# A change to a kernel

A Trainium2 kernel in Tile. Each change is traced through the code before it is run; then its result is given, and at the end why.

## The inputs

From the reference program:

~~~python
D_MODEL = 1024
BATCH = 1
SEQ = 512
DEPTH = 1
CHUNK = 64
CONV_CH = D_MODEL
CONV_WIDTH = 31
SG_WIDTH = D_MODEL
SG_HEADS = 8
SG_HEAD_DIM = SG_WIDTH // SG_HEADS
SG_BLOCK = 128
N_GROUPS = 4
EXPERTS_PER_GROUP = 8
N_EXPERTS = N_GROUPS * EXPERTS_PER_GROUP
TOP_K = 2
D_EXPERT = D_MODEL // 2
EXPERT_BLOCK = 256
IN_COLS = 2 * CONV_CH + 2 * SG_WIDTH + 2 * D_MODEL
EPS = 1e-6
N_HEADS_A = 8
HEAD_DIM_A = 64
N_IDX_HEADS = 16
IDX_DIM = 64
TOPK_MAX = 256
N_HEADS_B = 8
QK_NOPE_DIM = 64
QK_ROPE_DIM = 32
V_DIM_B = 64
Q_LORA = 384
KV_LORA = 256
D_MIX = N_HEADS_A * HEAD_DIM_A + N_HEADS_B * V_DIM_B
D_FF = 2816
ROPE_THETA = 10000.0
Q_BLOCK = 128
PROJ_SIZES = (
    N_HEADS_A * HEAD_DIM_A,
    HEAD_DIM_A,
    HEAD_DIM_A,
    N_IDX_HEADS * IDX_DIM,
    IDX_DIM,
    N_IDX_HEADS,
    Q_LORA,
    KV_LORA,
    QK_ROPE_DIM,
)
D_PROJ = sum(PROJ_SIZES)
_drawn_inputs = setup_inputs
def setup_inputs(seed=0):
    out = dict(first_inputs(seed))
    for name, value in second_inputs(seed + 1).items():
        if name != "x":
            out[name + "_2"] = value
    return out
def setup_inputs(seed=0):
    import zlib
    import numpy as np
    out = dict(_drawn_inputs(seed))
    spreads = {}
    factors = {'conv_ln_g': 2.897,
     'sg_ln_g': 3.708,
     'sg_ln_b': 3.307,
     'b_sg': 4.55,
     'b_router_group': 3.818,
     'b_router_expert': 4.312,
     'g_q_lat_2': 5.801,
     'g_kv_lat_2': 3.269,
     'g_ffn2_2': 3.158}
    for name, (base, spread) in spreads.items():
        noise = np.random.default_rng([zlib.crc32(name.encode()), seed]).standard_normal(out[name].shape)
        drawn = base * np.exp(spread * noise) if base else spread * noise
        out[name] = __import__('jax').numpy.asarray(drawn.astype(out[name].dtype))
    for name, factor in factors.items():
        out[name] = (out[name] * factor).astype(out[name].dtype)
    return out
~~~

## The kernel

This version passes the check below. Parts that the changes do not touch are left out, as marked.

~~~python
import math
from contextlib import ExitStack
import concourse.bass as bass
import concourse.tile as tile
from concourse import mybir
F32 = mybir.dt.float32
F32R = mybir.dt.float32r
I32 = mybir.dt.int32
AF = mybir.ActivationFunctionType
ALU = mybir.AluOpType
AX = mybir.AxisListType.X
DRAM = bass.MemoryType.DRAM
PSUM = bass.MemoryType.PSUM
T, D = 512, 1024
NT = T // 128
ND = D // 128
NE, NG, EG, DE = 32, 4, 8, 512
FF = 2816
NF = FF // 128
CW = 31
EPS = 1e-6
BIG = 1.0e30
TAKEN = -3.0e38
TOPK = 128
CONV_LATER = 2000
FFN_FIRST = 2
VLN_LATER = 150
LN_AT = (1, 4, 5)
OUT_AT = (2, 5, 8, 11)
MOE_LOADS, MOE_FIRST = 12, 16
MOE_MORE = {3: 20, 5: 24, 7: 26}
LAST = 2
EVERY = 1
AHEAD = 2
RAW = 2
SP_LAG = 4
EARLY = 100
NI, HA, HB = 16, 8, 8
IDX_SCALE = (NI * 64) ** -0.5
OOB = 1 << 20
VECS = [("norm_mix_g", 8), ("b_in", 48), ("conv_b", 8), ("conv_ln_g", 8), ("conv_ln_b", 8),
        ("b_conv_out", 8), ("b_sg_out", 8), ("b_out", 8), ("norm_ffn_g", 8), ("sg_ln_g", 8), ("sg_ln_b", 8), ("norm_final_g", 8),
        ("g_ffn1_2", 8), ("g_mix_2", 8), ("g_ffn2_2", 8), ("g_final_2", 8), ("g_q_lat_2", 3),
        ("g_kv_lat_2", 2), ("conv_w", 8 * CW)]
VOFF, _o = {}, 0
for _n, _w in VECS:
    VOFF[_n] = _o
    _o += _w
NV = _o
C_ID, C_U, C_IE, C_ID32, C_ID4, C_TOK, C_SLOT, NC_ = 0, 128, 256, 288, 320, 324, 328, 456
class Blocks:
    def __init__(self, tiles, n, w=512):
        self.tiles, self.n, self.w, self.per = tiles, n, w, 2048 // w
    def __getitem__(self, k):
        t, j = divmod(k, self.per)
        return self.tiles[t][:, j * self.w:(j + 1) * self.w]
class Stream:
    def __init__(self, net, items, loads, ahead):
        self.net, self.items, self.loads, self.ahead = net, items, loads, ahead
        self.raw, self.q, self.nl, self.ns, self.at = {}, [], 0, 0, 0
    def load(self, n):
        while self.nl < min(n, len(self.items)):
            key, fetch, _ = self.items[self.nl]
            if key not in self.raw:
                self.raw[key] = fetch()
            self.nl += 1
    def split(self, n):
        while self.ns < min(n, len(self.items)):
            self.load(self.ns + 1)
            key, _, view = self.items[self.ns]
            self.q.append(self.net.wtile(view(self.raw[key])))
            self.ns += 1
    def __next__(self):
        self.at += 1
        self.load(self.at + self.loads)
        self.split(self.at + self.ahead)
        return self.q.pop(0)
class Net:
    def __init__(self, tc, ctx, A, out):
        self.tc, self.nc, self.A, self.out, self.ctx = tc, tc.nc, A, out, ctx
        nc = self.nc
        ec = ctx.enter_context
        self.const = ec(tc.tile_pool(name="const", bufs=1))
        self.p8 = ec(tc.tile_pool(name="p8", bufs=16))
        self.p4 = ec(tc.tile_pool(name="p4", bufs=4))
        self.p2 = ec(tc.tile_pool(name="p2", bufs=5))
        self.wp = ec(tc.tile_pool(name="wp", bufs=3))
        self.sm = ec(tc.tile_pool(name="sm", bufs=2))
        self.pp = ec(tc.tile_pool(name="pp", bufs=8, space=PSUM))
        self.dr = ec(tc.tile_pool(name="dr", bufs=1, space=DRAM))
        c = self.const
        self.x = c.tile([128, ND, T], F32, name="x")
        self.vec = c.tile([128, NV], F32, name="vec")
        nc.scalar.dma_start(self.vec, A["vec"])
        self.cc = c.tile([128, NC_], F32, name="cc")
        nc.scalar.dma_start(self.cc, A["cc"])
        self.ident = self.cc[:, C_ID:C_ID + 128]
        self.ones = c.tile([128, 128], F32, name="ones")
        nc.vector.memset(self.ones, 1.0)
        self.table = self.dr.tile([T * NE, 4], I32, name="table")
        self.hrow = self.dr.tile([T, D], F32, name="hrow")
        self.yrow = self.dr.tile([2 * T, D], F32, name="yrow")
        self.pay = c.tile([128, NT, 2, 4], I32, name="pay")
        self.nsplit, self.every = 0, 1 << 30
        self.g12 = c.tile([128, ND], F32, name="g12")
        o1, o2 = VOFF["norm_final_g"], VOFF["g_ffn1_2"]
        nc.vector.tensor_tensor(self.g12, self.vec[:, o1:o1 + ND], self.vec[:, o2:o2 + ND], op=ALU.mult)
    def load_x(self):
        for k in range(ND):
            self.nc.sync.dma_start(self.x[:, k, :], self.A["x"][:, k, :])
    def v(self, name, k):
        o = VOFF[name] + k
        return self.vec[:, o:o + 1]
    def t8(self, shape, dt=F32):
        return self.p8.tile(shape, dt, name="t8", tag="t8")
    def t4(self, shape, dt=F32):
        return self.p4.tile(shape, dt, name="t4", tag="t4")
    def t2(self, n=512, dt=F32):
        return self.p2.tile([128, n], dt, name="t2", tag="t2")
    def s(self, name, shape, dt=F32, bufs=None):
        return self.sm.tile(shape, dt, name=name, tag=name, bufs=bufs)
    def keep(self, name, shape, dt=F32):
        return self.ph.tile(shape, dt, name=name, tag=name, bufs=1)
    def phase(self):
        return self.tc.tile_pool(name="ph", bufs=1)
    def ps(self):
        return self.pp.tile([128, 512], F32, name="ps", tag="ps")
    def blocks(self, n, dt=F32, w=512):
        return Blocks([self.t8([128, 2048], dt) for _ in range(-(-n * w // 2048))], n, w)
    def hilo(self, hi, lo, src):
        nc = self.nc
        nc.scalar.copy(hi, src)
        nc.vector.tensor_tensor(lo, src, hi.bitcast(F32), op=ALU.subtract)
    def half(self, hi, lo, src, g):
        a = self.nc.scalar.mul(hi, src, g)
        b = self.nc.vector.scalar_tensor_tensor(lo, src, g, hi.bitcast(F32), op0=ALU.mult, op1=ALU.subtract)
        return a, b
    def square(self, acc, src, first, scale=1.0):
        t = acc if first else self.t2()
        self.nc.scalar.activation(t, src, AF.Square, scale=scale)
        if not first:
            self.nc.vector.tensor_tensor(acc, acc, t, op=ALU.add)
    def wtile(self, view):
        shape = list(view.shape)
        wh = self.wp.tile(shape, F32R, name="wh", tag="wh")
        wl = self.wp.tile(shape, F32R, name="wl", tag="wl")
        self.nc.scalar.copy(wh, view)
        self.nsplit += 1
        eng = self.nc.gpsimd if self.nsplit % self.every == 0 else self.nc.vector
        eng.tensor_tensor(wl, view, wh.bitcast(F32), op=ALU.subtract)
        return wh, wl
    def stream(self, items, loads=4, ahead=2):
        return Stream(self, items, loads, ahead)
    def load8(self, src):
        def f():
            r = self.t8(list(src.shape))
            self.nc.sync.dma_start(r, src)
            return r
        return f
    def load4(self, src):
        def f():
            r = self.t4(list(src.shape))
            self.nc.sync.dma_start(r, src)
            return r
        return f
    def stat_items(self, name, src, ncol):
        return [((name, m // 2), self.load8(src[m // 2]),
                 (lambda r, h=m % 2: r[:, :, h * 128:h * 128 + 128])) for m in ncol]
    def mm3(self, acc, a, b, first, last):
        mm = self.nc.tensor.matmul
        mm(acc, a[1], b[0], start=first, stop=False)
        mm(acc, a[0], b[1], start=False, stop=False)
        mm(acc, a[0], b[0], start=False, stop=last)
# ... lines 174 to 186 left out
    def colsum(self, *sqs):
        p = self.ps()
        for n, sq in enumerate(sqs):
            for i in range(NT):
                self.nc.tensor.matmul(p[:, 2 * i:2 * i + 2], sq[:, i * 128:i * 128 + 128],
                                      self.ones[:, 0:2], start=n == 0 and i == 0, stop=n == len(sqs) - 1,
                                      skip_group_check=True)
        return p[:, 0:8].rearrange("p (a b) -> p a b", b=2)[:, :, 0]
    def rows(self, r):
        p = self.ps()
        for i in range(NT):
            self.nc.tensor.matmul(p[:, i * 128:i * 128 + 128],
                                  r[:, i:i + 1].to_broadcast([128, 128]), self.ident,
                                  start=True, stop=True)
        return p
    def bcast(self, r, nm):
        o = self.keep(nm, [128, 512])
        self.nc.scalar.copy(o, self.rows(r))
        return o
    def sumsq(self, blocks, n, scale=lambda k: 1.0):
        nc = self.nc
        acc = self.t2()
        for k in range(n):
            self.square(acc, blocks(k), k == 0, scale(k))
        return acc
    def rstd(self, accs, n, nm):
        nc = self.nc
        v = self.s("var", [128, NT])
        nc.vector.tensor_scalar(v, self.colsum(*accs), 1.0 / n, EPS, op0=ALU.mult, op1=ALU.add)
        return self.rsqrt(v, NT, nm)
    def halves(self, g):
        nc = self.nc
        xh, xl = self.blocks(ND, F32R), self.blocks(ND, F32R)
        for k in range(ND):
            self.half(xh[k], xl[k], self.x[:, k, :], g(k))
        return xh, xl
    def rms(self):
        return self.rstd([self.sumsq(lambda k: self.x[:, k, :], ND)], D, "rtok")
    def mixer(self):
        nc, A = self.nc, self.A
        mul, add, sub = ALU.mult, ALU.add, ALU.subtract
        w1 = A["w_in"]
        items = self.stat_items("w1", w1, range(16))
        for c in range(8, 12):
            for h in range(2):
                items.append((("w1", c), self.load8(w1[c]),
                              (lambda r, h=h: r[:, 4 * h:4 * h + 4, :])))
        items += self.stat_items("w1", w1, range(24, 48))
        for nm in ("w_sg_out", "w_conv_out", "w_out"):
# ... lines 236 to 239 left out
        st.load(4)
        g = lambda k: self.v("norm_mix_g", k)
        sq = self.t2()
        rh, rl = self.blocks(ND, F32R), self.blocks(ND, F32R)
        ws = [st.q.pop(0) for _ in range(2)]
        raw = [self.ps() for _ in range(2 * RAW)]
        for k in range(ND):
# ... lines 247 to 249 left out
            for (wh, wl), acc in zip(ws, raw):
                self.mm3(acc, (wh[:, k], wl[:, k]), (rh[k], rl[k]), k == 0, k == ND - 1)
        st.at += 2
        with self.tc.high_priority(offset=EARLY):
            rbc = self.bcast(self.rstd([sq], D, "rtok"), "rbc")
        for acc in raw[2:]:
            wh, wl = next(st)
            for k in range(ND):
                self.mm3(acc, (wh[:, k], wl[:, k]), (rh[k], rl[k]), k == 0, k == ND - 1)
        xh, xl = self.blocks(ND, F32R), self.blocks(ND, F32R)
        for k in range(ND):
            t = self.t2()
            nc.vector.scalar_tensor_tensor(t, self.x[:, k, :], g(k), rbc, op0=mul, op1=mul)
            self.hilo(xh[k], xl[k], t)
        def proj():
            if raw:
                t = self.t2()
                nc.vector.tensor_tensor(t, raw.pop(0), rbc, op=mul)
                return t
            wh, wl = next(st)
            acc = self.ps()
            for k in range(ND):
                self.mm3(acc, (wh[:, k], wl[:, k]), (xh[k], xl[k]), k == 0, k == ND - 1)
            return acc
        y = self.blocks(ND)
        sm = self.keep("ysum", [128, 512])
        for c in range(ND):
# ... lines 277 to 279 left out
            if c % 3 == 0:
                gps = self.t8([128, 3, 544])
                nc.gpsimd.memset(gps[:, :, 0:32], 0.0)
            gp = gps[:, c % 3, :]
# ... lines 284 to 286 left out
            with self.tc.high_priority(offset=-CONV_LATER):
                for j in range(CW):
                    w = self.v("conv_w", c * CW + j)
                    src = gp[:, 2 + j:2 + j + 512]
                    if j == 0:
                        nc.scalar.activation(y[c], src, AF.Identity, bias=self.v("conv_b", c), scale=w)
                    else:
                        nc.vector.scalar_tensor_tensor(y[c], src, w, y[c], op0=mul, op1=add)
                if c == 1:
                    nc.vector.tensor_tensor(sm, y[0], y[1], op=add)
                elif c > 1:
                    nc.vector.tensor_tensor(sm, sm, y[c], op=add)
        brow = self.t8([128, 2, 1024])
        nc.gpsimd.dma_start(brow[:, 0, :], A["b_v"].partition_broadcast(128))
        nc.gpsimd.dma_start(brow[:, 1, :], A["b_sg"].partition_broadcast(128))
        wsg = self.t8([128, 8, 128])
        nc.gpsimd.dma_start(wsg, A["w_sg"])
        nc.gpsimd.memset(wsg[64:128, :, 0:64], 0.0)
        v2 = [self.t8([128, 2, 1024]) for _ in range(2)]
        V = [v2[i // 2][:, i % 2, :] for i in range(NT)]
        for c in range(4):
# ... lines 308 to 320 left out
        with self.tc.high_priority(offset=-VLN_LATER):
# ... lines 322 to 333 left out
        def spatial(h):
            p = self.ps()
            for n in range(NT):
                nc.tensor.matmul(p[:, n * 128:n * 128 + 128], V[n][:, h * 128:h * 128 + 128],
                                 wsg[:, h, :], start=True, stop=True)
            t = self.t2()
            b = sgb[:, h:h + 1, :]
            nc.vector.scalar_tensor_tensor(t.rearrange("p (n q) -> p n q", q=128),
                                           p.rearrange("p (n q) -> p n q", q=128), self.v("sg_ln_g", h),
                                           b.to_broadcast([128, NT, 128]), op0=mul, op1=add)
            nc.vector.tensor_tensor(u[h], u[h], t, op=mul)
            self.hilo(sh[h], sl[h], u[h])
# ... lines 346 to 356 left out
        def proj2(rh, rl):
            wh, wl = next(st)
            acc = self.ps()
            for k in range(ND):
                self.mm3(acc, (wh[:, k], wl[:, k]), (rh[k], rl[k]), k == 0, k == ND - 1)
            return acc
# ... lines 363 to 415 left out
    def slots(self):
        nc = self.nc
        ini = self.t2(T * NE // 128 * 4, I32)
        ini4 = ini.rearrange("p (a c) -> p a c", c=4)
        nc.gpsimd.memset(ini4[:, :, 0:2], OOB)
        nc.gpsimd.memset(ini4[:, :, 2:4], 0)
        nc.gpsimd.dma_start(self.table.rearrange("(p a) c -> p (a c)", p=128), ini)
        tok = self.cc[:, C_TOK:C_TOK + NT].rearrange("p (i o) -> p i o", o=1)
        for j in range(2):
            nc.vector.tensor_copy(self.pay[:, :, j, 0:1], tok)
            nc.vector.tensor_scalar(self.pay[:, :, j, 1:2], tok, float(j * T), None, op0=ALU.add)
    def clear(self, j):
        if j == 0:
            self.zero = self.t4([128, D])
            self.nc.gpsimd.memset(self.zero, 0.0)
        self.tc.keep_in_program_order(self.nc.sync.dma_start(self.yrow[j * 128:j * 128 + 128, :], self.zero))
# ... lines 432 to 438 left out
        def step(k):
            nc.scalar.mul(hT[k], self.x[:, k, :], self.v("norm_ffn_g", k))
            self.square(acc, self.x[:, k, :], k == 0)
            for i in range(NT):
                nc.tensor.matmul(lg[:, i * W:i * W + W], hT[k][:, i * 128:i * 128 + 128], wr[:, k, :],
                                 start=k == 0 and i == 0, stop=k == ND - 1, skip_group_check=True)
        return step
    def weights(self, e, ws):
        items = []
        gv, uv, dv = (w.rearrange("(k p) f -> p k f", p=128) for w in ws)
        for kq in range(4):
            for nm, src in (("g", gv), ("u", uv)):
                h = kq // 2
                items.append(((nm, e, h), self.load8(src[:, 4 * h:4 * h + 4, :]),
                              (lambda r, q=kq % 2: r[:, 2 * q:2 * q + 2, :])))
        for k in range(4):
            items.append((("d", e, k // 2), self.load8(dv[:, 2 * (k // 2):2 * (k // 2) + 2, :]),
                          (lambda r, q=k % 2: r[:, q:q + 1, :])))
        return items[0:8], items[8:12]
    def moe_stream(self):
        A = self.A
        self.W3 = (A["w_gate"], A["w_up"], A["w_down"])
        wi = [self.weights(e, [w[e] for w in self.W3]) for e in range(NE)]
        items = list(wi[0][0])
        for e in range(NE):
            items += (wi[e + 1][0] if e + 1 < NE else []) + wi[e][1]
        self.mst = self.stream(items, loads=MOE_LOADS)
        self.mst.load(MOE_FIRST)
    def moe(self):
        nc, A, tc = self.nc, self.A, self.tc
        mul, add, sub = ALU.mult, ALU.add, ALU.subtract
        br = self.keep("br", [128, NG + NE])
        nc.gpsimd.dma_start(br, A["b_router"].partition_broadcast(128))
        W = NG + NE
# ... lines 473 to 482 left out
        L = self.keep("lg", [128, NT, W])
# ... lines 484 to 487 left out
        def small(nm, w, dt=F32):
            return self.keep(nm, [128, NT, w], dt)
        def col(off, w):
            return self.cc[:, off:off + w].rearrange("p (o w) -> p o w", o=1).to_broadcast([128, NT, w])
        def bc(t, w):
            return t.to_broadcast([128, NT, w])
        def red(nm, src, op):
            o = small(nm, 1)
            nc.vector.tensor_reduce(o, src, axis=AX, op=op)
            return o
        def first(nm, src, mx, w, desc):
            e = small(nm, w)
            nc.vector.tensor_tensor(e, src, bc(mx, w), op=ALU.is_equal)
            nc.vector.tensor_tensor(e, e, col(desc, w), op=mul)
            m = red(nm + "m", e, ALU.max)
            nc.vector.tensor_tensor(e, e, bc(m, w), op=ALU.is_equal)
            return e
        G, E = L[:, :, 0:NG], L[:, :, NG:W]
# ... lines 506 to 521 left out
        O = small("O", NE)
        nc.vector.tensor_tensor(O, o1, o2, op=add)
        P = small("P", NE)
# ... lines 525 to 527 left out
        rk = self.ps()
# ... lines 529 to 573 left out
        NR = T * NE
# ... lines 575 to 600 left out
        def gather(e):
            self.gather(xts[e % 4], tab[:, e, :])
# ... lines 603 to 607 left out
        for e in range(NE):
# ... lines 609 to 614 left out
            if e == NE - 2:
                ys = []
                for i in range(NT):
                    ya = self.t8([128, 2, D])
                    nc.gpsimd.dma_start(ya, yrow.rearrange("(j i p) d -> i p j d", j=2, p=128)[i])
                    ys.append(ya)
# ... lines 621 to 626 left out
            if e < NE - LAST:
                nc.gpsimd.indirect_dma_start(yrow, bass.IndirectOffsetOnAxis(ap=tab[:, e, 1:2], axis=0), y, None,
                                             bounds_check=2 * T - 1, oob_is_err=False)
            else:
                last.append(self.expert_rows(y, tab[:, e, :]))
        self.fst = self.ffn_stream(A["w1_gate"], A["w1_up"], A["w1_down"])
# ... lines 633 to 636 left out
        with tc.For_i(1, nr, 1) as b:
            with tc.For_i(0, NE, 1) as e:
                tb = self.keep("tabx", [128, 4], I32)
                nc.sync.dma_start(tb, trow[bass.ds(b * 128, 128), bass.ds(e * 4, 4)])
                ws = [w[bass.ds(e, 1)].rearrange("o k f -> (o k) f") for w in self.W3]
                st = self.stream(sum(self.weights(0, ws), []))
# ... lines 643 to 645 left out
    def add_rows(self, ys):
        nc = self.nc
        for i, ya in enumerate(ys):
            for h in range(2):
                p = self.ps()
                for k in range(4):
                    nc.tensor.transpose(p[:, k * 128:k * 128 + 128],
                                        ya[:, 0, (4 * h + k) * 128:(4 * h + k) * 128 + 128], self.ident)
                xs = self.x[:, 4 * h:4 * h + 4, i * 128:i * 128 + 128]
                nc.vector.tensor_tensor(xs, xs, p.rearrange("p (k t) -> p k t", t=128), op=ALU.add)
    def expert_rows(self, y, tab):
# ... lines 657 to 663 left out
        for i in range(NT):
            nc.vector.tensor_scalar(sel[:, i * 128:i * 128 + 128], self.cc[:, C_SLOT:C_SLOT + 128],
                                    off[:, i:i + 1], None, op0=ALU.is_equal)
        yT = self.t8([128, 2, D], F32R)
        self.hilo(yT[:, 0], yT[:, 1], y)
        return yT, sel
    def add_experts(self, ys):
        nc = self.nc
        n = 2 * len(ys)
        for k in range(ND):
            p = self.ps()
            for j in range(n):
                yT, sel = ys[j // 2]
                nc.tensor.matmul(p, yT[:, 1 - j % 2, k * 128:k * 128 + 128], sel, start=j == 0, stop=j == n - 1)
            nc.vector.tensor_tensor(self.x[:, k, :], self.x[:, k, :], p, op=ALU.add)
    def gather(self, xt, tab):
        self.nc.gpsimd.indirect_dma_start(xt, None, self.hrow, bass.IndirectOffsetOnAxis(ap=tab[:, 0:1], axis=0),
                                          bounds_check=T - 1, oob_is_err=False)
    def expert_x(self, xt):
        nc = self.nc
        xT = self.t8([128, 2, D], F32R)
        for h in range(2):
            p = self.ps()
            for k in range(4):
                nc.tensor.transpose(p[:, k * 128:k * 128 + 128],
                                    xt[:, (4 * h + k) * 128:(4 * h + k) * 128 + 128], self.ident)
            hs = slice(h * 512, h * 512 + 512)
            self.hilo(xT[:, 0, hs], xT[:, 1, hs], p)
        return xT
    def expert_up(self, st, xT, tab):
# ... lines 694 to 696 left out
        for kq in range(4):
            gw, uw = next(st), next(st)
            for acc, (wh, wl) in ((pg, gw), (pu, uw)):
                for q in range(2):
                    k = 2 * kq + q
                    ks = slice(k * 128, k * 128 + 128)
                    self.mm3(acc, (xT[:, 0, ks], xT[:, 1, ks]), (wh[:, q], wl[:, q]), k == 0, k == ND - 1)
        sg = self.t2()
        nc.scalar.activation(sg, pg, AF.Silu, scale=r)
        a = self.t2()
        self.tc.keep_in_program_order(
            nc.vector.scalar_tensor_tensor(a, pu, r, sg, op0=ALU.mult, op1=ALU.mult))
        return a
    def expert_tr(self, a):
        nc = self.nc
        p = self.ps()
        for k in range(4):
            nc.tensor.transpose(p[:, k * 128:k * 128 + 128], a[:, k * 128:k * 128 + 128], self.ident)
        aT = self.t4([128, 2, 512], F32R)
        self.hilo(aT[:, 0], aT[:, 1], p)
        return aT
    def expert_down(self, st, aT, tab):
        nc = self.nc
        tf = tab.bitcast(F32)
        py = [self.ps(), self.ps()]
        for k in range(4):
            wh, wl = next(st)
            ks = slice(k * 128, k * 128 + 128)
            for h in range(2):
                hs = slice(h * 512, h * 512 + 512)
                self.mm3(py[h], (aT[:, 0, ks], aT[:, 1, ks]), (wh[:, 0, hs], wl[:, 0, hs]), k == 0, k == 3)
        y = self.t4([128, D])
        for h in range(2):
            nc.scalar.mul(y[:, h * 512:h * 512 + 512], py[h], tf[:, 2:3])
        return y
    def rms2(self):
        nc = self.nc
        a1 = self.sumsq(lambda k: self.x[:, k, :], ND)
        a2 = self.sumsq(lambda k: self.x[:, k, :], ND, lambda k: self.v("norm_final_g", k))
        v = self.s("var", [128, NT])
        nc.vector.tensor_scalar(v, self.colsum(a1), 1.0 / D, EPS, op0=ALU.mult, op1=ALU.add)
# ... lines 738 to 745 left out
    def rms2_rows(self, rs):
        rbc = self.bcast(rs[1], "rbc")
        b1 = self.rows(rs[0])
        for k in range(ND):
            xk = self.x[:, k, :]
            self.nc.vector.scalar_tensor_tensor(xk, xk, self.v("norm_final_g", k), b1, op0=ALU.mult, op1=ALU.mult)
        return rbc
    KC = [(0, 8), (8, 8), (16, 6)]
    def ffn_stream(self, wg, wu, wd):
        items = []
        for m in range(NF):
            for nm, w in (("g", wg), ("u", wu)):
                items.append(((nm, m), self.load4(w[m]), (lambda r: r)))
        items += [(("d", m2, j), self.load8(wd[m2][:, k0:k0 + n, :]),
                   (lambda r, h=h: r[:, :, h * 128:h * 128 + 128]))
                  for m2 in range(4) for j, (k0, n) in enumerate(self.KC) for h in range(2)]
        return self.stream(items)
    def ffn(self, st, g, rms, rows):
        nc = self.nc
        mul, add = ALU.mult, ALU.add
# ... lines 766 to 768 left out
        for m in range(NF):
            pairs[m] = []
            for j in range(2):
                wh, wl = next(st)
                acc = self.ps()
                for k in range(ND):
                    self.mm3(acc, (wh[:, k], wl[:, k]), (xh[k], xl[k]), k == 0, k == ND - 1)
                pairs[m].append(acc)
            if m == 1:
                r = rms()
            if m == 2:
                rbc = rows(r)
            for q in (list(pairs) if rbc is not None else []):
                accs = pairs.pop(q)
                if q % 2 == 0:
                    ab.append(self.t8([128, 2, 2, 512], F32R))
                t = self.t2()
                nc.vector.tensor_tensor(t, accs[0], rbc, op=mul)
# ... lines 787 to 789 left out
                nc.vector.tensor_tensor(a, a, t, op=mul)
                self.hilo(ab[q // 2][:, 0, q % 2], ab[q // 2][:, 1, q % 2], a)
        for m2 in range(4):
            accs = [self.ps(), self.ps()]
            for k0, n in self.KC:
                for h in range(2):
                    wh, wl = next(st)
                    for k in range(n):
                        kk = k0 + k
                        t = ab[kk // 2]
                        self.mm3(accs[h], (wh[:, k], wl[:, k]), (t[:, 0, kk % 2], t[:, 1, kk % 2]),
                                 kk == 0, kk == NF - 1)
            for h in range(2):
                xm = self.x[:, 2 * m2 + h, :]
                nc.vector.scalar_tensor_tensor(xm, accs[h], 0.5, xm, op0=mul, op1=add)
    def rope_rows(self, acc, tab, n):
        nc = self.nc
        a, b = self.t2(), self.t2()
        nc.vector.tensor_tensor(a[0:n], acc[0:n], tab[0:n], op=ALU.mult)
        nc.vector.tensor_tensor(b[0:n], acc[n:2 * n], tab[n:2 * n], op=ALU.mult)
        return a, b
    def attention(self):
        nc, A = self.nc, self.A
        mul, add, sub = ALU.mult, ALU.add, ALU.subtract
        def tok_items(nm, w, c):
            return [((nm, c), self.load8(w[c]), (lambda r, h=h: r[:, 4 * h:4 * h + 4, :])) for h in range(2)]
        wf, wqi, wqa = A["w_f"], A["w_qi"], A["w_qa"]
        items = self.stat_items("wf", wf, [0])
# ... lines 818 to 820 left out
        for c in range(2):
            items += tok_items("qa", wqa, c)
        st = self.stream(items)
        self.every = EVERY
        st.split(2)
        xh, xl = self.halves(lambda k: self.v("g_mix_2", k))
        ct = self.t8([128, 4, 512])
        nc.scalar.dma_start(ct[:, 0:3], A["ct"])
        cb = self.keep("cb", [128, 512])
# ... lines 830 to 832 left out
        def proj():
            wh, wl = next(st)
            acc = self.ps()
            for k in range(ND):
                self.mm3(acc, (wh[:, k], wl[:, k]), (xh[k], xl[k]), k == 0, k == ND - 1)
            return acc
        def key(acc):
            a, b = self.rope_rows(acc, ktab, 64)
            r = self.t2()
            nc.vector.tensor_tensor(r[0:64], a[0:64], b[0:64], op=add)
            nc.vector.tensor_tensor(r[64:128], a[0:64], b[0:64], op=add)
            k = self.t4([128, 2, 512], F32R)
            self.hilo(k[:, 0], k[:, 1], r)
            return k
        def project(tiles, n):
            accs = {i: self.ps() for i in tiles}
            for h in range(2):
                wh, wl = next(st)
                for i in tiles:
                    tk = slice(i * 128, i * 128 + 128)
                    for k in range(4):
                        kk = 4 * h + k
                        self.mm3(accs[i][:, 0:n], (xh[kk][:, tk], xl[kk][:, tk]), (wh[:, k], wl[:, k]),
                                 kk == 0, kk == ND - 1)
            return accs
        def rotate(accs):
            m = len(accs)
            tp = [self.ps(), self.ps()]
            q = self.t8([128, 4, m * 128], F32R)
            for j, (i, acc) in enumerate(accs.items()):
                t = self.t2()
                a, b = t[:, 0:256], t[:, 256:512]
                def tab(o):
                    return t3[:, i, 32 * o:32 * o + 32].rearrange("p (o d) -> p o d", o=1)
                c8 = "p (h d) -> p h d"
                c4 = "p (h s d) -> p h s d"
                nc.vector.tensor_tensor(a.rearrange(c8, d=32), acc[:, 0:256].rearrange(c8, d=32),
                                        tab(0).to_broadcast([128, 8, 32]), op=mul)
                a4 = acc[:, 0:256].rearrange(c4, s=2, d=32)
                b4 = b.rearrange(c4, s=2, d=32)
                nc.vector.tensor_tensor(b4[:, :, 0, :], a4[:, :, 1, :], tab(1).to_broadcast([128, 4, 32]), op=mul)
                nc.vector.tensor_tensor(b4[:, :, 1, :], a4[:, :, 0, :], tab(2).to_broadcast([128, 4, 32]), op=mul)
                nc.vector.tensor_tensor(a, a, b, op=add)
                for p in range(2):
                    nc.tensor.transpose(tp[p][:, j * 128:j * 128 + 128], a[:, p * 128:p * 128 + 128], self.ident)
            A, B = slice(0, 64), slice(64, 128)
            for p in range(2):
                for h, (r, o) in enumerate(((A, B), (B, A))):
                    self.hilo(q[r, 2 * p + h], q[o, 2 * p + h], tp[p][r, 0:m * 128])
            return q
        def dots(p, q, h, js, k, e):
            mm = nc.tensor.matmul
            mm(p, q[:, h, js], k[:, 1, 0:e], start=True, stop=False)
            mm(p, q[:, h, js], k[:, 0, 0:e], start=False, stop=True)
        acc = proj()
        later = range(1, NT)
        accs = {0: project(later, 260)}
        rt = self.rms()
        rbc = self.rows(rt)
        ktab, qtab, krt, rkb = (ct[:, j] for j in range(4))
        nc.vector.tensor_tensor(ktab, ktab, rbc, op=mul)
        nc.vector.tensor_tensor(krt, krt, rbc, op=mul)
        for i in range(NT):
            nc.scalar.mul(t3[:, i, :], t3[:, i, :], rt[:, i:i + 1])
        rti = self.keep("rti", [128, NT])
        nc.vector.tensor_scalar(rti, rt, IDX_SCALE, None, op0=mul)
        ki = key(acc)
        wb = self.keep("wb", [128, NT, NI])
        sc = self.t8([128, NT - 1, 512])
        qi = {}
        def rotate_qi(c):
            for i in later:
                nc.scalar.mul(wb[:, i, 4 * c:4 * c + 4], accs[c][i][:, 256:260], rti[:, i:i + 1])
            qi[c] = rotate(accs.pop(c))
        def score_qi(c):
            q = qi.pop(c)
            for h in range(4):
                for i in later:
                    e = 128 * (i + 1)
                    p = self.ps()
                    js = slice((i - 1) * 128, i * 128)
                    dots(p[:, 0:e], q, h, js, ki, e)
                    t = self.t2()
                    nc.scalar.activation(t[:, 0:e], p[:, 0:e], AF.Relu)
                    hh = 4 * c + h
                    prior = cb[:, 512 - e:512] if hh == 0 else sc[:, i - 1, 0:e]
                    nc.vector.scalar_tensor_tensor(sc[:, i - 1, 0:e], t[:, 0:e], wb[:, i, hh:hh + 1], prior,
                                                   op0=mul, op1=add)
        accs[1] = project(later, 260)
        rotate_qi(0)
        accs[2] = project(later, 260)
        rotate_qi(1)
        score_qi(0)
        accs[3] = project(later, 260)
        rotate_qi(2)
        score_qi(1)
        kacc = proj()
        rotate_qi(3)
        score_qi(2)
        ka = key(kacc)
        acc = proj()
        score_qi(3)
        a, b = self.rope_rows(acc, krt, 32)
        nc.vector.tensor_tensor(a[64:128], acc[64:128], krt[64:128], op=mul)
        pe = krt[0:32]
        nc.vector.tensor_tensor(pe, a[0:32], b[0:32], op=add)
        peh, pel = ct[0:32, 0], pe
        nc.scalar.copy(peh.bitcast(F32R), pe)
        nc.vector.tensor_tensor(pel, pe, peh, op=sub)
        def latent(n, gname):
            both = self.blocks(2 * n, F32R) if n == 2 else None
            lh, ll = ([both[0], both[1]], [both[2], both[3]]) if both else (self.blocks(n, F32R), self.blocks(n, F32R))
            ss = self.t2()
            for m in range(n):
                acc = proj()
                g = self.v(gname, m)
                nc.scalar.mul(lh[m], acc, g)
                nc.vector.scalar_tensor_tensor(ll[m], acc, g, lh[m].bitcast(F32), op0=mul, op1=sub)
                if m == 0:
                    nc.scalar.activation(ss, acc, AF.Square)
                else:
                    t = self.t2()
                    nc.scalar.activation(t, acc, AF.Square)
                    nc.vector.tensor_tensor(ss, ss, t, op=add)
            return lh, ll, ss
        def latent_rstd(ss, n, gname):
            v = self.s("var", [128, NT])
            nc.vector.tensor_scalar(v, self.colsum(ss), 1.0 / (128 * n), None, op0=mul)
            nc.vector.tensor_tensor(v, v, rt, op=mul)
            nc.vector.tensor_tensor(v, v, rt, op=mul)
            nc.vector.tensor_scalar(v, v, EPS, None, op0=add)
            r = self.rsqrt(v, NT, "rl" + gname)
            nc.vector.tensor_tensor(r, r, rt, op=mul)
            return r
        lqh, lql, sq = latent(3, "g_q_lat_2")
        Va = self.keep("Va", [128, NT, 64])
        tp = self.ps()
        for i in range(NT):
            nc.tensor.transpose(tp[:, i * 64:i * 64 + 64], a[64:128, i * 128:i * 128 + 128],
                                self.ident[64:128, 64:128])
        nc.scalar.copy(Va.rearrange("p i d -> p (i d)"), tp[:, 0:NT * 64])
        lkh, lkl, sk = latent(2, "g_kv_lat_2")
        rq = latent_rstd(sq, 3, "g_q_lat_2")
        accs[0] = project(range(NT), 256)
        rk = latent_rstd(sk, 2, "g_kv_lat_2")
        nc.vector.tensor_tensor(qtab, qtab, self.rows(rq), op=mul)
        accs[1] = project(range(NT), 256)
        nc.scalar.copy(rkb, self.rows(rk))
        qa = [rotate(accs.pop(c)) for c in range(2)]
        uv = self.t4([128, 2, 512])
        nc.sync.dma_start(uv, A["w_uv"])
        uvh, uvl = self.wtile(uv)
        Vm = self.t8([128, NT, 512])
        for i in range(NT):
            tk = slice(i * 128, i * 128 + 128)
            acc = self.ps()
            for k in range(2):
                self.mm3(acc, (lkh[k][:, tk], lkl[k][:, tk]), (uvh[:, k], uvl[:, k]), k == 0, k == 1)
            nc.scalar.mul(Vm[:, i, :], acc, rk[:, i:i + 1])
        items = []
        for c in range(4):
            items += [(("uk", c), self.load4(A["w_uk"][c]), (lambda r: r))]
            items += [(("uq", c), self.load4(A["w_uq"][c]), (lambda r, h=h: r[:, :, h * 128:h * 128 + 128]))
                      for h in range(2)]
        st2 = self.stream(items)
        mh, ml = {}, {}
        def mix_tile(j):
            if j in mh:
                return mh[j], ml[j]
            t = self.t8([128, 2, 2, 512], F32R)
            for q in range(2):
                mh[j + q], ml[j + q] = t[:, 0, q], t[:, 1, q]
            return mh[j], ml[j]
        kn = {}
        def mla_head(h):
            if h % 2 == 0:
                wh, wl = next(st2)
                acc = self.ps()
                for k in range(2):
                    self.mm3(acc, (wh[:, k], wl[:, k]), (lkh[k], lkl[k]), k == 0, k == 1)
                kn[0] = self.t2()
                nc.vector.tensor_tensor(kn[0], acc, rkb, op=mul)
            qk = self.t8([128, 4, 512], F32R)
            self.hilo(qk[0:64, 2], qk[0:64, 3], kn[0][64 * (h % 2):64 * (h % 2) + 64])
            nc.scalar.copy(qk[64:96, 2], peh)
            nc.scalar.copy(qk[64:96, 3], pel)
            wh, wl = next(st2)
            acc = self.ps()
            for k in range(3):
                self.mm3(acc, (wh[:, k], wl[:, k]), (lqh[k], lql[k]), k == 0, k == 2)
            a, b = self.t2(), self.t2()
            nc.vector.tensor_tensor(a[0:96], acc[0:96], qtab[0:96], op=mul)
            nc.vector.tensor_tensor(b[64:96], acc[96:128], qtab[96:128], op=mul)
            nc.vector.tensor_tensor(a[64:96], a[64:96], b[64:96], op=add)
            self.hilo(qk[0:96, 0], qk[0:96, 1], a[0:96])
            def score(p, i):
                tk = slice(i * 128, i * 128 + 128)
                e = 128 * (i + 1)
                self.mm3(p, (qk[0:96, 0, tk], qk[0:96, 1, tk]), (qk[0:96, 2, 0:e], qk[0:96, 3, 0:e]), True, True)
            return score, lambda s: Vm[:, s, h * 64:h * 64 + 64]
        def choose(r):
            for i in later:
                w = sc[:, i - 1, 0:128 * (i + 1)]
                m8 = self.s("m8_%d" % i, [128, 8])
                nc.vector.max(m8, w)
                nc.vector.match_replace(w, m8, w, TAKEN)
        def dsa_head(h):
            def score(p, i):
                dots(p, qa[h // 4], h % 4, slice(i * 128, i * 128 + 128), ka, 128 * (i + 1))
            return score, lambda s: Va[:, s, :]
        mla = dict(make=mla_head, bias=lambda i: cb[:, 384 - 128 * i:512], scale=96 ** -0.5,
                   out=lambda c: mix_tile(4 + c), copy=nc.scalar.copy)
        dsa = dict(make=dsa_head, bias=lambda i: cb[:, 384:512] if i == 0 else sc[:, i - 1, 0:128 * (i + 1)],
                   scale=64 ** -0.5, out=mix_tile, copy=nc.vector.tensor_copy)
        wo = A["w_o2"]
        ks = ((4, 5, 6, 7), (0, 1, 2, 3))
        items = [(("wo", c, j), self.load4(wo[c][:, ks[j][0]:ks[j][0] + 4, :]), (lambda r: r))
                 for j in range(2) for c in range(4)]
        st3 = self.stream(items)
        def project_out(j, cs):
            ws = [next(st3) for c in cs]
            accs = [self.ps() for m in range(2 * len(cs))]
            for n, k in enumerate(ks[j]):
                for m, acc in enumerate(accs):
                    (wh, wl), o = ws[m // 2], slice(m % 2 * 128, m % 2 * 128 + 128)
                    self.mm3(acc, (wh[:, n, o], wl[:, n, o]), (mh[k], ml[k]), n == 0, n == 3)
            for m, acc in enumerate(accs):
                xm = self.x[:, 2 * cs[0] + m, :]
                nc.vector.tensor_tensor(xm, acc, xm, op=add)
        self.every = 1 << 30
        self.heads(mla)
        for r in range(TOPK // 8):
            choose(r)
            if r in OUT_AT:
                project_out(0, [OUT_AT.index(r)])
        for i in later:
            w = sc[:, i - 1, 0:128 * (i + 1)]
            nc.vector.tensor_scalar(w, w, TAKEN, -BIG, op0=ALU.not_equal, op1=mul)
        self.heads(dsa)
        project_out(1, (0, 1))
        project_out(1, (2, 3))
    PO = [0, 128, 384, 768]
    SO = [0, 512, 896, 1152]
    def head_scores(self, score, bias, scale, rs):
# ... lines 1077 to 1079 left out
        P = self.t8([128, 1280])
# ... lines 1081 to 1083 left out
        def part(i):
            return P[:, self.PO[i]:self.PO[i] + 128 * (i + 1)]
        for i in range(NT):
# ... lines 1087 to 1089 left out
            nc.vector.tensor_tensor_reduce(part(i), p, bias(i), 1.0, -3.0e38, op0=ALU.add,
                                           op1=ALU.max, accum_out=mx[:, i:i + 1])
        nc.vector.tensor_scalar(nm, mx, -scale, None, op0=ALU.mult)
        for i in range(NT):
            nc.scalar.activation(part(i), part(i), AF.Exp, bias=nm[:, i:i + 1], scale=scale,
                                 accum_out=su[:, i:i + 1])
        nc.vector.reciprocal(rs, su)
        return P
    def head_transpose(self, P, copy):
        nc = self.nc
        tb = [self.ps() for _ in range(3)]
        tw = [(0, 0), (1, 0), (2, 0), (1, 384)]
        for s in range(NT):
            b, o = tw[s]
            for i in range(s, NT):
                nc.tensor.transpose(tb[b][:, o + (i - s) * 128:o + (i - s) * 128 + 128],
                                    P[:, self.PO[i] + s * 128:self.PO[i] + s * 128 + 128], self.ident)
        copy(P[:, 0:512], tb[0])
        nc.scalar.copy(P[:, 512:896], tb[1][:, 0:384])
        nc.scalar.copy(P[:, 896:1152], tb[2][:, 0:256])
        nc.scalar.copy(P[:, 1152:1280], tb[1][:, 384:512])
    def pair_values(self, PT, V, rs, oh, ol):
        acc = self.ps()
        r = self.ps()
        for s in range(NT):
            for h in range(2):
                self.nc.tensor.matmul(acc[64 * h:64 * h + 64, s * 128:512], V[h](s),
                                      PT[h][:, self.SO[s]:self.SO[s] + 512 - s * 128],
                                      start=s == 0, stop=s == NT - 1, skip_group_check=True)
        for i in range(NT):
            for h in range(2):
                self.nc.tensor.matmul(r[64 * h:64 * h + 64, i * 128:i * 128 + 128],
                                      rs[:, h, i:i + 1].to_broadcast([128, 64]), self.ident,
                                      start=True, stop=True)
        o = self.t2()
        self.nc.scalar.copy(o, r)
        self.nc.vector.tensor_tensor(o, acc, o, op=ALU.mult)
        self.hilo(oh, ol, o)
    def heads(self, kind, lag=2):
        P, V, S, R = {}, {}, {}, {}
        for h in range(-1, 8 + lag):
            if h + 1 < 8:
                S[h + 1], V[h + 1] = kind["make"](h + 1)
            if 0 <= h < 8:
                if h % 2 == 0:
                    R[h // 2] = self.s("rsu", [128, 2, NT], bufs=3)
                P[h] = self.head_scores(S[h], kind["bias"], kind["scale"], R[h // 2][:, h % 2, :])
            g = h - lag
            if g >= 0:
                self.head_transpose(P[g], kind["copy"])
                if g % 2 == 1:
                    self.pair_values([P[g - 1], P[g]], [V[g - 1], V[g]], R[g // 2], *kind["out"](g // 2))
    def finish(self):
        nc = self.nc
        last = self.t2()
        accs = [self.sumsq(lambda k: self.x[:, k, :], ND - 1), last]
        self.square(last, self.x[:, ND - 1, :], True)
        rbc = self.rows(self.rstd(accs, D, "rtok"))
        for k in range(ND):
            o = self.t2()
            nc.vector.scalar_tensor_tensor(o, self.x[:, k, :], self.v("g_final_2", k), rbc,
                                           op0=ALU.mult, op1=ALU.mult)
            nc.sync.dma_start(self.out[k * 128:k * 128 + 128, :], o)
    def dump(self):
        for k in range(ND):
            self.nc.sync.dma_start(self.out[k * 128:k * 128 + 128, :], self.x[:, k, :])
def layout(inputs):
    import numpy as np
    g = {k: np.asarray(v) for k, v in inputs.items()}
    g = {k: (v[0] if k not in ("norm_final_g", "g_final_2") else v) for k, v in g.items()}
    def chunks(w, n):
        K, M = w.shape
        return np.ascontiguousarray(w.reshape(K // 128, 128, M // n, n).transpose(2, 1, 0, 3))
    def cols(v):
        return v.reshape(-1, 128).T
    A = {}
    A["x"] = np.ascontiguousarray(g["x"].T.reshape(ND, 128, T).transpose(1, 0, 2))
    vec = [(g[n].reshape(CW, ND, 128).transpose(2, 1, 0).reshape(128, -1) if n == "conv_w" else cols(g[n]))
           for n, _ in VECS]
    A["vec"] = np.ascontiguousarray(np.concatenate(vec, axis=1))
# ... lines 1170 to 1186 left out
        A[n] = chunks(g[n], 256)
# ... lines 1188 to 1195 left out
    w = g["w_in_2"]
    qa, ka, va, qi, ki, wi, cq, ckv, kr = np.split(w, np.cumsum([512, 64, 64, 1024, 64, 16, 384, 256]), axis=1)
    def swap(m):
        h = m.shape[1] // 2
        return np.concatenate([m[:, h:], m[:, :h]], axis=1)
    A["w_f"] = chunks(np.concatenate([ki, swap(ki), ka, swap(ka), kr, swap(kr), va, cq, ckv], axis=1), 256)
    A["w_qi"] = chunks(np.concatenate([m for j in range(4) for m in
                                       (qi[:, 256 * j:256 * j + 256], wi[:, 4 * j:4 * j + 4])], axis=1), 260)
    A["w_qa"] = chunks(qa, 256)
    uq = g["w_uq_2"].reshape(384, HB, 96)
    A["w_uq"] = chunks(np.concatenate([m for h in range(HB) for m in
                                       (uq[:, h], swap(uq[:, h, 64:]))], axis=1), 256)
    ukv = g["w_ukv_2"].reshape(256, HB, 128)
    A["w_uk"] = chunks(ukv[:, :, 0:64].reshape(256, 512), 128)
    A["w_uv"] = chunks(ukv[:, :, 64:128].reshape(256, 512), 512)[0]
    A["w_o2"] = chunks(g["w_out_2"], 256)
    pos = np.arange(T, dtype=np.float32)
    def rope(dim):
        inv = np.float32(10000.0) ** (-np.arange(0, dim, 2, dtype=np.float32) / np.float32(dim))
        ang = pos[:, None] * inv[None, :]
        return np.cos(ang), np.sin(ang)
# ... lines 1217 to 1228 left out
def program(tc, ctx, A, out):
    n = Net(tc, ctx, A, out)
    def ffn2():
        n.ffn(n.ffn_stream(A["w2_gate"], A["w2_up"], A["w2_down"]), lambda k: n.v("g_ffn2_2", k),
              n.rms, lambda r: n.bcast(r, "rbc"))
    def ffn1():
        n.ffn(n.fst, lambda k: n.g12[:, k:k + 1], n.rms2, n.rms2_rows)
    for f in (n.mixer, n.moe, ffn1, n.attention, ffn2, n.finish):
        with n.phase() as n.ph:
            f()
def kernel(**inputs):
# ... lines 1240 to 1244 left out
    A = {k[3:]: nc.dram_tensor(k, v.shape, mybir.dt.from_np(v.dtype), kind="ExternalInput").ap()
         for k, v in arrays.items()}
    out = nc.dram_tensor("out_0", (D, T), F32, kind="ExternalOutput").ap()
# ... lines 1248 to 1252 left out
~~~

## The check

Each version is built for the chip and then run in the instruction-level simulator with its race detector on. The run must end, and the outputs must be finite and agree with the reference within bounds. A version can fail by a data race, a semaphore race, a deadlock, NaN or inf, wrong values, a read of memory that it has not written, or a refusal by the build. The simulator fills memory that was never written with NaN and refuses most reads of bytes that still belong to an earlier tile. Tile gives a tile its slot at its first write; tiles of one tag take their slots in the order in which the code first writes them, while other ready work may be reordered; a deadlock over slots is found when the kernel is built.

## Change 1, to the kernel above

~~~diff
--- before.py
+++ after.py
@@ -31,6 +31,7 @@
 MOE_MORE = {3: 20, 5: 24, 7: 26}
 LAST = 2
 EVERY = 1
+MLA_ACT = 1
 AHEAD = 2
 RAW = 2
 SP_LAG = 4
@@ -978,17 +979,6 @@
         nc.vector.tensor_tensor(qtab, qtab, self.rows(rq), op=mul)
         accs[1] = project(range(NT), 256)
         nc.scalar.copy(rkb, self.rows(rk))
-        qa = [rotate(accs.pop(c)) for c in range(2)]
-        uv = self.t4([128, 2, 512])
-        nc.sync.dma_start(uv, A["w_uv"])
-        uvh, uvl = self.wtile(uv)
-        Vm = self.t8([128, NT, 512])
-        for i in range(NT):
-            tk = slice(i * 128, i * 128 + 128)
-            acc = self.ps()
-            for k in range(2):
-                self.mm3(acc, (lkh[k][:, tk], lkl[k][:, tk]), (uvh[:, k], uvl[:, k]), k == 0, k == 1)
-            nc.scalar.mul(Vm[:, i, :], acc, rk[:, i:i + 1])
         items = []
         for c in range(4):
             items += [(("uk", c), self.load4(A["w_uk"][c]), (lambda r: r))]
@@ -1004,6 +994,10 @@
                 mh[j + q], ml[j + q] = t[:, 0, q], t[:, 1, q]
             return mh[j], ml[j]
         kn = {}
+        kk2 = self.t8([128, 2, 2, 512], F32R)
+        for b in range(2):
+            nc.scalar.copy(kk2[64:96, b, 0], peh)
+            nc.scalar.copy(kk2[64:96, b, 1], pel)
         def mla_head(h):
             if h % 2 == 0:
                 wh, wl = next(st2)
@@ -1012,10 +1006,9 @@
                     self.mm3(acc, (wh[:, k], wl[:, k]), (lkh[k], lkl[k]), k == 0, k == 1)
                 kn[0] = self.t2()
                 nc.vector.tensor_tensor(kn[0], acc, rkb, op=mul)
-            qk = self.t8([128, 4, 512], F32R)
-            self.hilo(qk[0:64, 2], qk[0:64, 3], kn[0][64 * (h % 2):64 * (h % 2) + 64])
-            nc.scalar.copy(qk[64:96, 2], peh)
-            nc.scalar.copy(qk[64:96, 3], pel)
+            qk = self.t4([128, 2, 512], F32R)
+            kb = kk2[:, h % 2]
+            self.hilo(kb[0:64, 0], kb[0:64, 1], kn[0][64 * (h % 2):64 * (h % 2) + 64])
             wh, wl = next(st2)
             acc = self.ps()
             for k in range(3):
@@ -1028,8 +1021,20 @@
             def score(p, i):
                 tk = slice(i * 128, i * 128 + 128)
                 e = 128 * (i + 1)
-                self.mm3(p, (qk[0:96, 0, tk], qk[0:96, 1, tk]), (qk[0:96, 2, 0:e], qk[0:96, 3, 0:e]), True, True)
+                self.mm3(p, (qk[0:96, 0, tk], qk[0:96, 1, tk]), (kb[0:96, 0, 0:e], kb[0:96, 1, 0:e]), True, True)
             return score, lambda s: Vm[:, s, h * 64:h * 64 + 64]
+        made = [mla_head(0)]
+        qa = [rotate(accs.pop(c)) for c in range(2)]
+        uv = self.t4([128, 2, 512])
+        nc.sync.dma_start(uv, A["w_uv"])
+        uvh, uvl = self.wtile(uv)
+        Vm = self.t8([128, NT, 512])
+        for i in range(NT):
+            tk = slice(i * 128, i * 128 + 128)
+            acc = self.ps()
+            for k in range(2):
+                self.mm3(acc, (lkh[k][:, tk], lkl[k][:, tk]), (uvh[:, k], uvl[:, k]), k == 0, k == 1)
+            nc.scalar.mul(Vm[:, i, :], acc, rk[:, i:i + 1])
         def choose(r):
             for i in later:
                 w = sc[:, i - 1, 0:128 * (i + 1)]
@@ -1041,9 +1046,10 @@
                 dots(p, qa[h // 4], h % 4, slice(i * 128, i * 128 + 128), ka, 128 * (i + 1))
             return score, lambda s: Va[:, s, :]
         mla = dict(make=mla_head, bias=lambda i: cb[:, 384 - 128 * i:512], scale=96 ** -0.5,
-                   out=lambda c: mix_tile(4 + c), copy=nc.scalar.copy)
+                   out=lambda c: mix_tile(4 + c), copy=nc.scalar.copy if MLA_ACT else nc.vector.tensor_copy,
+                   made=made)
         dsa = dict(make=dsa_head, bias=lambda i: cb[:, 384:512] if i == 0 else sc[:, i - 1, 0:128 * (i + 1)],
-                   scale=64 ** -0.5, out=mix_tile, copy=nc.vector.tensor_copy)
+                   scale=64 ** -0.5, out=mix_tile, copy=nc.vector.tensor_copy, made=[])
         wo = A["w_o2"]
         ks = ((4, 5, 6, 7), (0, 1, 2, 3))
         items = [(("wo", c, j), self.load4(wo[c][:, ks[j][0]:ks[j][0] + 4, :]), (lambda r: r))
@@ -1129,7 +1135,7 @@
         P, V, S, R = {}, {}, {}, {}
         for h in range(-1, 8 + lag):
             if h + 1 < 8:
-                S[h + 1], V[h + 1] = kind["make"](h + 1)
+                S[h + 1], V[h + 1] = kind["made"].pop() if kind["made"] else kind["make"](h + 1)
             if 0 <= h < 8:
                 if h % 2 == 0:
                     R[h // 2] = self.s("rsu", [128, 2, NT], bufs=3)
~~~

### Trace

1. The diff, hunk by hunk.
 - Constants: `MLA_ACT = 1` is added.
 - The block `qa = [rotate(...)]`, `uv`, `uvh, uvl`, `Vm` and its loop is removed from its place after `nc.scalar.copy(rkb, self.rows(rk))`.
 - `kk2`, a t8 tile of [128,2,2,512] F32R, is added, with four ScalarE copies of `peh`/`pel` into partitions 64:96.
 - In `mla_head`, `qk` moves from t8 [128,4,512] to t4 [128,2,512]. The key halves go to `kb = kk2[:, h % 2]`.
 - `score` reads `kb`. Then `made = [mla_head(0)]` is followed by the moved block. Tags touched by the new order: ps, t2, t4, t8, wh, wl.
 - The `mla` and `dsa` dicts gain `made`, and `copy` is chosen by `MLA_ACT`.
 - `heads` takes `kind["made"].pop()` if the list is non-empty.

2. `MLA_ACT` and `made`. `nc.scalar.copy if MLA_ACT` gives the same copy as before. At h = -1 `heads(mla)` pops the pair for head 0; afterwards the list is empty and `make(1)` to `make(7)` run. `dsa` has an empty list, so it makes all eight heads. `Vm` in the returned lambda is read only in `pair_values`, after its assignment. Names and counts are right.

3. `kk2`. Is every byte written before `score` reads `kb[0:96]`? Partitions 64:96 are filled for b = 0 and 1, halves 0 and 1, at full width 512. Partitions 0:64 come from `self.hilo(kb[0:64, 0], kb[0:64, 1], ...)`. All 96 are covered, and the tile is F32R as the matmul operand was. `peh` and `pel` are written earlier by the `pe` lines. `make(2)` overwrites `kk2[:, 0]` after `score(0)` was traced at h = 0, while `score(1)` uses `kk2[:, 1]`. `kb` is local to each call, so head 1's closure keeps index 1. The data is right.

4. t4, four slots. Order of first writes: `ki`, `ka`, then at the first `next(st2)` `load(5)` gives uk0, uq0, uk1, uq1, then qk0, then `uv`. `ka` stays for the dsa heads. uq1 needs uk0's slot, freed by the split of item 0; qk0 takes uq0's, as `split(3)` splits items 0, 1, 2; `uv` takes uk1's after `split(4)`. Then `make(1)` loads uk2 into `uv`'s slot and writes qk1 when qk0 or uq1 is freed. `score(0)` does not need qk1, so it can run first. In `make(2)` the split of item 5 frees uq1 for uq2, and qk2 takes uk2's slot. In `make(3)` uk3 takes qk1's, and qk3 waits on `score(2)`, which does not need it. Taken alone, this tag has no cycle.

5. wh/wl, three slots each. The order is items 0, 1, 2, 3, uv, 4, 5. Item 3 replaces item 0 after the `kn[0]` matmuls and uv replaces item 1 after head 0's query matmuls. Each slot's reader comes earlier in the code. This tag alone adds no wait on a later tile.

6. PSUM at the new point. Tag ps has `bufs=8`, one bank a tile. `accs = {i: self.ps() for i in tiles}` with `range(NT)` takes four for `accs[0]` and four for `accs[1]`. `rows(rq)` lies between them and is released by the `qtab` multiply. The colsum for `rk` is also between and is released by its `tensor_scalar`. After `accs[1]` is first written, all eight banks are held by the two groups. Their only readers are the vector operations of `rotate`.

7. The next ps tile is `p` in `nc.scalar.copy(rkb, self.rows(rk))`, the ninth. Who frees a bank for it? Only `rotate(accs[0])`: `nc.vector.tensor_tensor(a..., acc[:, 0:256]..., tab(0)...)` and the two lines reading `a4`. Before the change this was possible although traced later. `t = self.t2()` was the next t2 tile in order, and those operations need only `acc` and `t3`. Tile j = 0 could go into a t2 slot, free `accs[0][0]`, and let `rows(rk)` run. More banks followed for `tp`.

8. Now the same question with the change. t2 first writes after the latent sums are, in code order: `kn[0]`, then `a` and `b` of `mla_head(0)`, and only then `t` of `rotate`. All share tag "t2" in `p2`, and tiles of one tag are first written in code order. So `rotate`'s first write cannot precede that of `kn[0]`.

9. `kn[0]` is written by `nc.vector.tensor_tensor(kn[0], acc, rkb, op=mul)`. It needs `rkb`, which needs `rows(rk)`. It also needs `acc`, the tenth ps tile in order, behind `rows(rk)`. The circle:
 - `rows(rk)` needs a bank from `accs[0]` or `accs[1]`;
 - a bank is freed only by `rotate`'s vector reads, the first of which writes `t`;
 - `t` is ordered after `kn[0]`, `a` and `b`;
 - `kn[0]` needs `rkb`, hence `rows(rk)`.

10. Can a way out be found? Five t2 slots do not help, because the block is order and not space. `rows(rk)` cannot move ahead of `accs[1]`, since its first write comes after those four in tag ps. The second and third `rotate` reads write `b`, a slice of the same `t`, and are traced after the first. `wb` and the other users of `accs` concern the index projections and are done with. No other reader of `accs[0]` or `accs[1]` is printed, and `rotate`, `project`, `rows` and `mla_head` are printed whole. The Trainium skill's PSUM page gives 8 banks per partition of 512 fp32 values each, so no spare bank exists for a ninth full-width tile.

11. t8, briefly. Nine long-lived tiles remain during the mla heads (`ct`, `sc`, two query latents, one key latent, two `qa`, `Vm`, `kk2`), plus P tiles and two mix tiles. The per-head `qk` tiles are gone from this tag, so the load falls. The lines of `head_scores` that are left out do not bear on step 9.

12. Weighing. The data paths of `kk2`, `kb` and `made` are right, and tags t4, wh/wl and t8 close. The fault is the position of `mla_head(0)` between `accs[1]` and `rotate`. With all eight banks held, it puts three t2 tiles ahead of the only operations that free a bank, and the first of them needs the ninth bank. This holds on every schedule that keeps tag order, so the build should find a deadlock over slots before any value is computed.

Verdict before the run: it deadlocks (chance of passing: 5 in 100).

### Result

The version deadlocked.

~~~text
DeadlockException: Deadlock detected!
Tile ps_13164 (needed by I-13165, InstMatmult from kernel.py::199) is waiting for a slot of tag 'ps' (without tag= or offset=, a tile's tag is its name) of pool 'pp' (bufs=8); all of that tag's slots are held by ps_12929, ps_12930, ps_12931, ps_12932, ps_13064, ps_13065, ps_13066, ps_13067.
Tile wh_13207 (needed by I-13209, InstTensorCopy from kernel.py::148) is waiting for a slot of tag 'wh' (without tag= or offset=, a tile's tag is its name) of pool 'wp' (bufs=3); all of that tag's slots are held by wh_13183, wh_13187, wh_13191.
If the tiles on a line above must be live at the same time, raise bufs= for their tag or give some of them another tag.
  line 1254, in kernel: with tile.TileContext(nc) as tc, ExitStack() as ctx:
~~~

## Trying a fix

Step 9 found it: `ps_13164` is the bank of `rows(rk)`; `ps_12929` to `ps_12932` are `accs[0]`, `ps_13064` to `ps_13067` are `accs[1]`. `wh_13207`, item 3 of `st2`, only follows. Tracing both `rotate` calls before `made` puts their `t2` writes ahead of `kn[0]`.

~~~diff
--- before.py
+++ after.py
@@ -1024,6 +1024,6 @@
                 self.mm3(p, (qk[0:96, 0, tk], qk[0:96, 1, tk]), (kb[0:96, 0, 0:e], kb[0:96, 1, 0:e]), True, True)
             return score, lambda s: Vm[:, s, h * 64:h * 64 + 64]
+        qa = [rotate(accs.pop(c)) for c in range(2)]
         made = [mla_head(0)]
-        qa = [rotate(accs.pop(c)) for c in range(2)]
         uv = self.t4([128, 2, 512])
         nc.sync.dma_start(uv, A["w_uv"])
~~~

The first `t` of `rotate` again precedes `kn[0]`, so a bank of `accs[0]` comes free for `rows(rk)`, as in the passing version. Head 0 still precedes `Vm`. The remaining risk is in `t4`: with `ka` kept, three slots carry `uk`, `uq` and `qk`; `qk1` waits for `score(0)`, which needs no later `t4` tile. `kk2` adds one `t8` tile, while the per-head ones are gone. A pass is likely. Chance of passing: 87 in 100.

The patched version passed the check.

The patched version passed, though not on a chip; the run confirms the order, not each slot step of the forecast. The patch cures the fault and gives up only tracing head 0 before `rotate`. "`qk1` waits for `score(0)`" is too narrow: the split of item 5 can free `uq1` instead, as step 4 said. Placing `mla_head(0)` between the two `rotate` calls also looks possible, but is untested.

## Why change 1 failed

The deciding rule, given with the check, is that tiles of one tag are first written in code order, so a free t2 slot could not help `rotate`. The message has no t2 line, which fits order and not space. In the passing kernel the same lines were safe because `rotate` came directly after the `rkb` copy: the next t2 tile was its own `t`, which needs no further bank.

On a chip. The build stops while the instructions are being ordered, so no program exists and nothing reaches a chip.

The trace in hindsight. The forecast before the first run was right, and by the real cause. Steps 6 to 9 decided it and hold: the holders named in the message bear out step 6, and the patched version, which changes only the order of `made` and `qa`, bears out steps 8 and 9. Step 5 looked at wh/wl by itself; the wh wait in the message is the same circle seen from the fourth split. Step 4 is too narrow on `qk3`: the split of item 8 can free `uq2` for it, so `score(2)` is not its only way to a slot; no circle follows from either. Step 11 left `head_scores` open, and nothing in the result rests on it. The data paths cleared in steps 2 and 3 were not reached in the failing version; the patched version ran them, and its values passed.

To carry over. When a block is moved ahead of the code that drains PSUM, count the banks held at that point, then list the tiles the block puts earlier in every tag the draining code also writes. If every bank is held, only that draining code can free one, one of those tiles needs the next bank, and the reads that free a bank themselves first write a later tile of its tag, the tag order closes a circle even with free slots in that tag.
